# A change to a kernel

A Trainium2 kernel in raw Bass. Each change is traced through the code before it is run; then its result is given, and at the end why.

## The inputs

From the reference program:

~~~python
D_MODEL = 1024
BATCH = 1
SEQ = 256
DEPTH = 2
BLOCK = 128
EPS = 1e-6
ROPE_BASE = 10000.0
MLA_HEADS = 8
MLA_NOPE = 64
MLA_ROPE = 32
MLA_V = 64
MLA_Q_RANK = 384
MLA_KV_RANK = 256
RET_HEADS = 8
RET_DK = 64
RET_DV = 128
SWA_HEADS = 16
SWA_KV_HEADS = 2
SWA_DIM = 64
WINDOW = 128
SB_HEADS = 8
SB_DIM = 64
D_FF = 3584
N_EXPERTS = 8
TOP_K = 2
MOE_BLOCK = 256
AB_SPLITS = (MLA_Q_RANK, MLA_KV_RANK, MLA_ROPE, RET_HEADS * RET_DK, RET_HEADS * RET_DK, RET_HEADS * RET_DV, RET_HEADS * RET_DV)
AB_IN = sum(AB_SPLITS)
AB_MIX = MLA_HEADS * MLA_V + RET_HEADS * RET_DV
CD_SPLITS = (SWA_HEADS * SWA_DIM, SWA_KV_HEADS * SWA_DIM, SWA_KV_HEADS * SWA_DIM, SB_HEADS * SB_DIM, SB_HEADS * SB_DIM, SB_HEADS * SB_DIM)
CD_IN = sum(CD_SPLITS)
CD_MIX = SWA_HEADS * SWA_DIM + SB_HEADS * SB_DIM
kernel_name = "hybrid_mla_retention_swa_stickbreak_moe"
_drawn_inputs = setup_inputs
def setup_inputs(seed: int = 0) -> dict:
    key = jax.random.key(seed)
    ks = iter(jax.random.split(key, 32))
    NE = (DEPTH + 1) // 2
    NO = DEPTH // 2
    def w(shape, fan_in):
        return jax.random.normal(next(ks), shape, jnp.float32) * (fan_in ** -0.5)
    def gain(shape):
        return 1.0 + 0.02 * jax.random.normal(next(ks), shape, jnp.float32)
    return {
        'x': jax.random.normal(next(ks), (BATCH, SEQ, D_MODEL), jnp.float32),
        'ab_norm': gain((NE, D_MODEL)),
        'ab_w_in': w((NE, D_MODEL, AB_IN), D_MODEL),
        'mla_q_norm': gain((NE, MLA_Q_RANK)),
        'mla_w_uq': w((NE, MLA_Q_RANK, MLA_HEADS * (MLA_NOPE + MLA_ROPE)), MLA_Q_RANK),
        'mla_kv_norm': gain((NE, MLA_KV_RANK)),
        'mla_w_ukv': w((NE, MLA_KV_RANK, MLA_HEADS * (MLA_NOPE + MLA_V)), MLA_KV_RANK),
        'ret_gn': gain((NE, RET_HEADS * RET_DV)),
        'ab_w_out': w((NE, AB_MIX, D_MODEL), AB_MIX),
        'ffn_norm': gain((NE, D_MODEL)),
        'ffn_w_gate': w((NE, D_MODEL, D_FF), D_MODEL),
        'ffn_w_up': w((NE, D_MODEL, D_FF), D_MODEL),
        'ffn_w_down': w((NE, D_FF, D_MODEL), D_FF),
        'cd_norm': gain((NO, D_MODEL)),
        'cd_w_in': w((NO, D_MODEL, CD_IN), D_MODEL),
        'swa_sinks': 0.5 * jax.random.normal(next(ks), (NO, SWA_HEADS), jnp.float32),
        'cd_w_out': w((NO, CD_MIX, D_MODEL), CD_MIX),
        'moe_norm': gain((NO, D_MODEL)),
        'moe_router': w((NO, D_MODEL, N_EXPERTS), D_MODEL),
        'moe_w_gate': w((NO, N_EXPERTS, D_MODEL, D_FF), D_MODEL),
        'moe_w_up': w((NO, N_EXPERTS, D_MODEL, D_FF), D_MODEL),
        'moe_w_down': w((NO, N_EXPERTS, D_FF, D_MODEL), D_FF),
        'final_norm': gain((D_MODEL,)),
    }
def setup_inputs(seed=0):
    import zlib
    import numpy as np
    out = dict(_drawn_inputs(seed))
    spreads = {}
    factors = {'mla_q_norm': 8.0,
     'mla_kv_norm': 3.275,
     'ret_gn': 3.955,
     'cd_norm': 3.147,
     'swa_sinks': 26.665,
     'final_norm': 7.989,
     'ffn_norm': 3.0,
     'moe_norm': 4.513}
    for name, (base, spread) in spreads.items():
        noise = np.random.default_rng([zlib.crc32(name.encode()), seed]).standard_normal(out[name].shape)
        drawn = base * np.exp(spread * noise) if base else spread * noise
        out[name] = __import__('jax').numpy.asarray(drawn.astype(out[name].dtype))
    for name, factor in factors.items():
        out[name] = (out[name] * factor).astype(out[name].dtype)
    return out
~~~

## The kernel

This version passes the check below. Parts that the changes do not touch are left out, as marked.

~~~python
from contextlib import ExitStack
import concourse.bass as bass
from concourse import mybir
F32 = mybir.dt.float32
F32R = mybir.dt.float32r
I32 = mybir.dt.int32
U32 = mybir.dt.uint32
ALU = mybir.AluOpType
ACT = mybir.ActivationFunctionType
AX = mybir.AxisListType.X
P = 128
TB = 2
D = 1024
KD = D // P
# ... lines 15 to 26 left out
KM = MIX // P
FF = 3584
FC = 512
NFC = FF // FC
# ... lines 31 to 33 left out
UNIT = 1024
NBUF = 4
SLOT = 2048
SLOT_BYTES = SLOT * 4
U_AB_IN = 0
U_AB_OUT = U_AB_IN + AB_UNITS
U_FFN = U_AB_OUT + KM
U_CD_IN = U_FFN + 12 * NFC
# ... lines 42 to 44 left out
MOE_SLOTS = 14
def moe_items():
    items = [("g", 0), ("u", 0)]
    for c in range(1, NFC):
        items += [("g", c), ("u", c), ("d", c - 1)]
    return items + [("d", NFC - 1)]
CONST_WIDTHS = dict(
# ... lines 52 to 60 left out
def trunk(nc, x, consts, decay_t, ab_w_in, w_uq, w_ukv, ab_w_out, f_gate, f_up, f_down,
          cd_w_in, cd_w_out, router, m_gate, m_up, m_down, moe_gain, final_gain, out):
    with ExitStack() as ctx:
        base = 16640
        def place(name, shape, dt=F32, at=None):
            return nc.alloc_sbuf_tensor_at(name, shape, dt, offset=base + at)[tuple(slice(None) for _ in shape)]
        H_AT, XN_AT, XT_AT, SPLIT_AT = 0, 8192, 16384, 32768
        RING_AT = SPLIT_AT + 32768
        CONST_BYTES = 4 * NCONST
        CONST_OFF = RING_AT + 7 * SLOT_BYTES
        ARENA = CONST_OFF + (CONST_BYTES + 63) // 64 * 64 + 1024
        SMALL = ARENA - 1024
        RINGB_AT = (229344 - base - 7 * SLOT_BYTES) // 64 * 64
        assert RINGB_AT >= ARENA + 19968, (RINGB_AT, ARENA)
        h = place("h", [P, TB, D], at=H_AT)
        xn = place("xn", [P, TB, D], at=XN_AT)
        xT_hi = place("xT_hi", [P, KD, 256], F32R, at=XT_AT)
        xT_lo = place("xT_lo", [P, KD, 256], F32R, at=XT_AT + 8192)
        xT32 = place("xT32", [P, KD, 256], at=XT_AT)
        w_hi = place("w_hi", [P, NBUF, UNIT], F32R, at=SPLIT_AT)
        w_lo = place("w_lo", [P, NBUF, UNIT], F32R, at=SPLIT_AT + 16384)
        ring = [place(f"ring{s}", [P, SLOT], at=RING_AT + s * SLOT_BYTES) for s in range(7)]
        ring += [place(f"ring{s + 7}", [P, SLOT], at=RINGB_AT + s * SLOT_BYTES) for s in range(7)]
        cst = place("cst", [P, NCONST], at=CONST_OFF)
        small = place("small", [P, 256], at=SMALL)
        def const(name, a=0, b=None):
            o = CONST_AT[name]
            return cst[:, o + a:o + (CONST_WIDTHS[name] if b is None else b)]
        qT = place("qT", [P, MLA_H, 256], at=ARENA)
        kT = place("kT", [P, MLA_H, 256], at=ARENA + 8192)
        rT = place("rT", [P, 8, 256], at=ARENA + 16384)
        vh = place("vh", [P, TB, 512], at=ARENA + 24576)
        rope_t = place("rope_t", [P, 1024], at=ARENA + 28672)
        s_sb = [place(f"s_sb{i}", [P, 384], at=ARENA + 32768 + 1536 * i) for i in range(2)]
# ... lines 95 to 103 left out
        lat_q = place("lat_q", [P, TB, 384], at=ARENA + 60672)
        rqk = place("rqk", [P, TB, 1024], at=ARENA + 58368)
        rg = place("rg", [P, TB, 1024], at=ARENA + 58368)
        qh = place("qh", [P, TB, 768], at=ARENA + 66560)
        mix = place("mix", [P, TB, 1024], at=ARENA + 66560)
        gn_t = place("gn_t", [P, 256], at=ARENA + 74752)
        assert ARENA + 77056 <= 229344 - base
        decay = place("decay", [P, RET_H, 256], at=RING_AT + 5 * SLOT_BYTES)
        rqk_raw = place("rqk_raw", [P, TB, 1024], at=XN_AT)
# ... lines 113 to 118 stand in the diff
        fT_last_lo = place("fT_last_lo", [P, 4, 256], F32R, at=ARENA + 16384)
        cT = place("cT", [P, 18, 256], at=ARENA)
        kdup = place("kdup", [P, TB, 256], at=ARENA + 18432)
        L1_AT = RINGB_AT
        sq1 = place("sq1", [P, TB, 1024], at=L1_AT)
        bqk1 = place("bqk1", [P, TB, 1024], at=L1_AT + 8192)
        s_sb1 = [place(f"s_sb1{i}", [P, 386], at=L1_AT + 16384 + 1600 * i) for i in range(2)]
        p_sb1 = [place(f"p_sb1{i}", [P, 386], at=L1_AT + 19584 + 1600 * i) for i in range(2)]
        sv1 = place("sv1", [P, TB, 128], at=L1_AT + 22784)
# ... lines 128 to 133 left out
        mixT1_lo_sb = place("mixT1_lo_sb", [P, 4, 256], F32R, at=XT_AT)
        xe_hi = place("xe_hi", [P, KD, CAP], F32R, at=XT_AT)
        xe_lo = place("xe_lo", [P, KD, CAP], F32R, at=XT_AT + 8192)
        eh = [place(f"eh{i}", [P, FC], at=ARENA + 2048 * i) for i in range(2)]
        hT_hi = [place(f"hT_hi{i}", [P, 4, CAP], F32R, at=(ARENA + 4096, XT_AT + 4096)[i]) for i in range(2)]
        hT_lo = [place(f"hT_lo{i}", [P, 4, CAP], F32R, at=(ARENA + 6144, XT_AT + 6144)[i]) for i in range(2)]
        squares = place("squares", [P, D], at=XT_AT)
        g_moe_row = place("g_moe_row", [P, D], at=XT_AT + 12288)
        y_hi = place("y_hi", [P, D], F32R, at=ARENA + 8192)
        y_rows = place("y_rows", [P, D], at=ARENA + 8192)
        xe_rows = place("xe_rows", [P, D], at=XT_AT + 12288)
        y_lo = place("y_lo", [P, D], F32R, at=XT_AT + 12288)
# ... lines 146 to 159 left out
        router_sb = place("router_sb", [P, KD, NE], at=SMALL + 768)
# ... lines 161 to 164 left out
        pb = [ctx.enter_context(nc.psum_tensor(f"bank{i}", [P, 512], F32))[:, :] for i in range(8)]
        def sem(name):
            return ctx.enter_context(nc.semaphore(name))
        slot_full = [sem(f"slot_full{s}") for s in range(MOE_SLOTS)]
        hi_ready, split_ready, unit_used = (sem(n) for n in ("hi_ready", "split_ready", "unit_used"))
        dve_step, act_step = sem("dve_step"), sem("act_step")
        tables_in = sem("tables_in")
        consts_in, x_in, decay_in, router_in, gain_in, g_moe_in, rows_scaled, out_done = (
            sem(n) for n in ("consts_in", "x_in", "decay_in", "router_in", "gain_in", "g_moe_in", "rows_scaled",
                             "out_done"))
        sq_done, rms_done, rstd_done, xn_done, xT_banked, xT_hi_done, xT_done, h_done = (
            sem(n) for n in ("sq_done", "rms_done", "rstd_done", "xn_done", "xT_banked", "xT_hi_done",
                             "xT_done", "h_done"))
        ab_evac = sem("ab_evac")
        mla_p = sem("mla_p")
        mix_done, mixT_banked, mixT_hi_done, mixT_done, outp_banked = (
            sem(n) for n in ("mix_done", "mixT_banked", "mixT_hi_done", "mixT_done", "outp_banked"))
        lat_rms, lat_inverse, lat_banked, latT_done, qkv_banked, qh_done, kvh_done, nope_done, qrope_done, \
            kcat_done, rqk_done, q_banked, k_banked, r_banked, qT_done, kT_done, rT_done, silu_rg = (
                sem(n) for n in ("lat_rms", "lat_inverse", "lat_banked", "latT_done", "qkv_banked", "qh_done",
                                 "kvh_done", "nope_done", "qrope_done", "kcat_done", "rqk_done", "q_banked",
                                 "k_banked", "r_banked", "qT_done", "kT_done", "rT_done", "silu_rg"))
        s_banked, nm_done, exp_done, pT_banked, pT_done, pv_done = (
            sem(n) for n in ("s_banked", "nm_done", "exp_done", "pT_banked", "pT_done", "pv_done"))
# ... lines 189 to 196 stand in the diff
            sem(n) for n in ("z_banked", "ln_done", "sp_done", "acc_banked", "t_done", "a_done",
                             "sb_pv"))
        logits_banked, shifted, exp_logits, sel_done, pos_banked, count_done = (
            sem(n) for n in ("logits_banked", "shifted", "exp_logits", "sel_done", "pos_banked", "count_done",))
        pick_done, y_scaled, pickT_done = (sem(n) for n in ("pick_done", "y_scaled", "pickT_done"))
        rows_banked, spare_done, rows_done, row_ready, gates_done = (
            sem(n) for n in ("rows_banked", "spare_done", "rows_done", "row_ready", "gates_done"))
        h_out, xn_out, rows_in, added, row_free, h_back = (
            sem(n) for n in ("h_out", "xn_out", "rows_in", "added", "row_free", "h_back"))
        gather_banked, gather_hi, gathered, pgt_banked, e_silu, e_prod, h_banked, hT_done, hT_lo_done, y_done, \
            sc_banked, sc_done = (
                sem("e_" + n) for n in ("gather_banked", "gather_hi", "gathered", "pgt_banked", "silu", "prod",
                                        "h_banked", "hT", "hT_lo", "y", "sc_banked", "sc_done"))
        posm = rt[:, 0:16].rearrange("p (e t) -> p e t", t=TB)
        class Steps:
            def __init__(self, sem, eng=None):
                self.sem, self.n, self.eng = sem, 0, eng
            def __call__(self, ins):
                self.n += 1
                ins.then_inc(self.sem, 1)
            def settle(self):
                self.eng.wait_ge(self.sem, self.n)
        vs, as_ = Steps(dve_step), Steps(act_step)
        def f32(ap):
            return ap.bitcast(F32)
        def bc(ap, n, at=1):
# ... lines 223 to 225 left out
        def mm3(out_, a_hi, a_lo, b_hi, b_lo, first, last, **kw):
            nc.tensor.matmul(out_, a_hi, b_hi, start=first, stop=False, **kw)
            nc.tensor.matmul(out_, a_hi, b_lo, start=False, stop=False, **kw)
            return nc.tensor.matmul(out_, a_lo, b_hi, start=False, stop=last, **kw)
        def hi_unit(act, src, buf, width, full, unit):
            act.wait_ge(*full)
            act.wait_ge(unit_used, unit + 1)
            nc.scalar.activation(w_hi[:, buf, 0:width], src, ACT.Copy).then_inc(hi_ready, 1)
        def lo_unit(dve, src, buf, width, unit):
            dve.wait_ge(hi_ready, unit + 1)
            nc.vector.tensor_tensor(w_lo[:, buf, 0:width], src, f32(w_hi[:, buf, 0:width]),
                                    ALU.subtract).then_inc(split_ready, 1)
# ... lines 238 to 248 left out
        def turned_act(act, use, gain, dst):
            for k in range(KD):
                act.wait_ge(xT_banked, 4 * use + k // 2 + 1)
                nc.scalar.activation(dst[:, k, :], norm_bank(use, k), ACT.Copy,
                                     scale=const(gain, k, k + 1)).then_inc(xT_hi_done, 1)
        def turned_dve(dve, use, gain):
            for k in range(KD):
                dve.wait_ge(xT_hi_done, KD * use + (k // 2) * 2 + 2)
                nc.vector.scalar_tensor_tensor(
                    out=xT_lo[:, k, :], in0=norm_bank(use, k), scalar=const(gain, k, k + 1),
                    in1=f32(xT_hi[:, k, :]), op0=ALU.mult, op1=ALU.subtract).then_inc(xT_done, 1)
        def norm_bank(use, k):
            return pb[{2: (2, 3, 4, 6), 3: (6, 7, 2, 3)}.get(use, (4, 5, 6, 7))[k // 2]][:, (k % 2) * 256:(k % 2) * 256 + 256]
        def norm_pe(pe, use):
# ... lines 263 to 265 left out
            for k in range(KD):
# ... lines 267 to 276 left out
        def add_to_h(banks, by_block):
            order = [(tb, n) for tb in range(TB) for n in range(2)]
            for tb, n in order if by_block else sorted(order, key=lambda o: o[1]):
                w = slice(n * 512, n * 512 + 512)
                nc.vector.tensor_tensor(h[:, tb, w], h[:, tb, w], pb[banks[2 * tb + n]], ALU.add).then_inc(h_done, 1)
# ... lines 282 to 296 left out
        def ab_load(sp, c, half):
# ... lines 298 to 300 left out
            sp.dma_start(ring[s][:, 0:4 * w].rearrange("p (k n) -> p k n", k=4), src).then_inc(slot_full[s], 16)
# ... lines 302 to 330 left out
        def l0_act(act):
            def evac(c):
                act.wait_ge(unit_used, 4 * c + 4 + NBUF)
# ... lines 334 to 375 left out
            def r_turned(r):
                act.wait_ge(r_banked, r + 1)
                nc.scalar.activation(rT[:, 2 * r:2 * r + 2, :].rearrange("p h t -> p (h t)"), pb[RT_BANK],
                                     ACT.Copy).then_inc(rT_done, 1)
# ... lines 380 to 387 left out
            def turned_copy(i):
# ... lines 389 to 391 left out
                nc.scalar.activation(pT_sb[i % 2], pb[MLA_PT][:, 0:384], ACT.Copy).then_inc(pT_done, 1)
            def mixed_hi(k):
# ... lines 394 to 397 left out
                if k == 4:
                    act.wait_ge(unit_used, AB_UNITS + NBUF)
# ... lines 400 to 444 left out
        def l0_dve(dve):
# ... lines 446 to 496 left out
            def normalised(i):
# ... lines 498 to 502 left out
                nc.vector.tensor_scalar(p[:, P:384], p[:, P:384], r[:, 1:2], None, ALU.mult).then_inc(mla_p, 1)
            def mixed_lo(k):
                dve.wait_ge(mixT_hi_done, k + 1 if k < 4 else (k | 1) + 1)
                nc.vector.scalar_tensor_tensor(out=mixT_part(k, mla_lo, ret_lo), in0=mixT_bank(k),
                                               scalar=const("g_mix", k, k + 1), in1=f32(mixT_part(k, mla_hi, ret_hi)),
                                               op0=ALU.mult, op1=ALU.subtract).then_inc(mixT_done, 1)
            def decayed(i):
# ... lines 510 to 515 left out
                nc.vector.tensor_tensor(a[:, 0:256], z[:, 0:256], decay[:, i, :], ALU.mult).then_inc(ret_decayed, 1)
                nc.vector.tensor_tensor(a[:, 256:384], z[:, 256:384], decay[:, i, 0:P],
                                        ALU.mult).then_inc(ret_decayed, 1)
# ... lines 519 to 586 left out
            dve.wait_ge(unit_used, U_AB_OUT + KM + NBUF)
            add_to_h([0, 2, 1, 3], True)
        def l0_pe(pe):
            def project(d):
                c, u = d // 4, d % 4
                w = AB_CHUNKS[c][1]
                pe.wait_ge(split_ready, d + 1)
                if c == 0:
                    pe.wait_ge(xT_done, 2 * u + 2)
# ... lines 596 to 603 left out
                ins.then_inc(unit_used, 1)
            def output(d):
                k = d - AB_UNITS
                pe.wait_ge(split_ready, d + 1)
# ... lines 608 to 616 left out
                ins.then_inc(unit_used, 1)
# ... lines 618 to 625 left out
            def keys_values(tb):
                pe.wait_ge(latT_done, 1)
                pe.wait_ge(slot_full[6], 16)
# ... lines 629 to 634 left out
            def queries(tb):
                pe.wait_ge(latT_done, 2)
                pe.wait_ge(kvh_done, 2)
                for nh in range(2):
                    pe.wait_ge(slot_full[4 + nh], 16)
# ... lines 640 to 765 left out
        def cd_load(sp, j):
# ... lines 767 to 771 left out
            sp.dma_start(ring[s][:, :].rearrange("p (k n) -> p k n", n=width), src).then_inc(slot_full[s], 16)
        def out1_load(sp, i):
# ... lines 774 to 776 left out
            sp.dma_start(ring[s].rearrange("p (k n) -> p k n", k=4), src).then_inc(slot_full[s], 16)
# ... lines 778 to 799 left out
        def l1_act(act):
            def evac(c):
                act.wait_ge(unit_used, U_CD_IN + CHUNK_END[c] + NBUF)
# ... lines 803 to 827 left out
            def turned_copy(i):
# ... lines 829 to 831 left out
                nc.scalar.activation(pT_sb1[i % 2], pb[PT_BANK][:, 0:384], ACT.Copy).then_inc(pT_done, 1)
            def mixed_hi(k):
# ... lines 834 to 837 left out
                nc.scalar.activation(mixT1_hi[:, k, :], mixT1_bank(k), ACT.Copy).then_inc(mixT_hi_done, 1)
# ... lines 839 to 882 left out
        def l1_dve(dve):
# ... lines 884 to 905 left out
            def normalised(i):
# ... lines 907 to 911 left out
                nc.vector.tensor_scalar(p[:, 129:385], p[:, 129:385], r[:, 1:2], None, ALU.mult).then_inc(p_done, 1)
            def mixed_lo(k):
                dve.wait_ge(mixT_hi_done, KM + k + 1)
                nc.vector.tensor_tensor(mixT1_lo(k), mixT1_bank(k), f32(mixT1_hi[:, k, :]),
                                        ALU.subtract).then_inc(mixT_done, 1)
            def softplus(j):
# ... lines 918 to 922 left out
                nc.vector.tensor_tensor(v, v, bc(const("before"), 2), ALU.mult).then_inc(sp_done, 1)
            def masked(j):
# ... lines 925 to 927 left out
                nc.vector.tensor_tensor(sb_a[j % 3], pb[Z_BANKS[j % 2]][:, 0:384], const("sb_neg"),
                                        ALU.add).then_inc(t_done, 1)
# ... lines 930 to 956 left out
            for n in range(2):
                dve.wait_ge(unit_used, U_CD_OUT + KM - 1 + n + NBUF)
                for tb in range(TB):
                    w = slice(n * 512, n * 512 + 512)
                    nc.vector.tensor_tensor(h[:, tb, w], h[:, tb, w], pb[OUT1_BANKS[n][tb]], ALU.add).then_inc(h_done, 1)
        def l1_pe(pe):
            def project(d):
                pe.wait_ge(split_ready, U_CD_IN + d + 1)
# ... lines 965 to 968 left out
                if d in (0, 1):
                    pe.wait_ge(xT_done, 2 * KD + 4 * d + 4)
# ... lines 971 to 983 left out
                ins.then_inc(unit_used, 1)
            def output(d):
                n, kp = OUT1_ORDER[d - CD_UNITS]
                buf = (U_CD_IN + d) % NBUF
                pe.wait_ge(split_ready, U_CD_IN + d + 1)
# ... lines 989 to 1000 left out
                ins.then_inc(unit_used, 1)
# ... lines 1002 to 1035 left out
            def z_scores(j):
# ... lines 1037 to 1040 left out
                nc.tensor.matmul(z[:, 0:256], k[:, 0:P], q[:, 0:256], start=True, stop=False,
                                 skip_group_check=True)
                nc.tensor.matmul(z[:, 256:384], k[:, P:256], q[:, P:256], start=False, stop=False,
                                 skip_group_check=True).then_inc(z_banked, 1)
            def log_after(j):
                pe.wait_ge(sp_done, j + 1)
                z, sp_ = pb[Z_BANKS[j % 2]], sb_sp[j % 3]
                nc.tensor.matmul(z[:, 0:256], const("incl"), sp_[:, 0:256], start=False, stop=False,
                                 skip_group_check=True)
                nc.tensor.matmul(z[:, P:256], const("negones"), sp_[:, 256:384], start=False, stop=False,
                                 skip_group_check=True)
                nc.tensor.matmul(z[:, 256:384], const("incl"), sp_[:, 256:384], start=False, stop=True,
                                 skip_group_check=True).then_inc(acc_banked, 1)
# ... lines 1054 to 1109 left out
        def f_unit(kind, c):
            if kind == "d":
                return U_FFN + 8 + 12 * c + 4
            return U_FFN + 8 + 12 * (c - 1) + (0 if kind == "g" else 8)
        F_SLOT = dict(g=0, u=2, d=4)
        F_BEFORE = dict(g=5, u=5, d=1)
        def f_src(kind, half, u):
            return ring[F_SLOT[kind] + half][:, u * UNIT:u * UNIT + UNIT]
        def f_load(sp, kind, c, half):
            s = F_SLOT[kind] + half
            if kind == "d":
                dst = ring[s].rearrange("p (k n) -> p k n", k=2)
                src = f_down[0, bass.ds(c * FC + half * 256, 256), :].rearrange("(k p) n -> p k n", p=P)
            else:
                dst = ring[s].rearrange("p (k n) -> p k n", k=4)
# ... lines 1125 to 1151 stand in the diff
            for t in range(4):
                pe.wait_ge(split_ready, first + t + 1)
                for tb in range(TB):
                    for n in range(2):
                        w, tk = slice(n * 512, n * 512 + 512), slice(tb * P, tb * P + P)
# ... lines 1157 to 1214 stand in the diff
                d_lo(dve, d)
            dve.wait_ge(unit_used, U_CD_IN + NBUF)
            add_to_h([4, 5, 6, 7], False)
        def ffn_pe(pe):
# ... lines 1219 to 1225 stand in the diff
                f_gate_up(pe, "u", c, f_unit("u", c))
# ... lines 1227 to 1233 stand in the diff
            f_down_pe(pe, G_LAST + 8, False, False)
            pe.wait_ge(f_lo_done, 2 * NFC + 2)
            f_down_pe(pe, G_LAST + 12, False, True, fT_last_hi, fT_last_lo)
        items = moe_items()
        plan = [(kind, c, half) for kind, c in items for half in range(2)]
        UPE = 2 * len(plan)
        SC_BANKS = (6, 7, 2, 3)
        m_slot = [(m + 7) % MOE_SLOTS for m in range(len(plan))]
        M_BEFORE = [loaded[s] for s in range(MOE_SLOTS)]
        def m_loaded(m, q):
            s = m_slot[m]
            return slot_full[s], 16 * (3 * q + (M_BEFORE[s] + m // MOE_SLOTS + 1))
        def m_done(m, q):
            return split_ready, UPE * q + (U_MOE + 2 * m + 2)
        def m_used(kind, c, q):
            return unit_used, UPE * q + (U_MOE + 4 * items.index((kind, c)) + 4 + NBUF)
        def m_load(sp, m, e):
            kind, c, half = plan[m]
            s = m_slot[m]
            if kind == "d":
                dst = ring[s].rearrange("p (k n) -> p k n", k=2)
                src = m_down[0, bass.ds(e, 1), c * FC + half * 256:c * FC + half * 256 + 256, :].rearrange(
                    "e (k p) n -> p (e k) n", p=P)
            else:
                dst = ring[s].rearrange("p (k n) -> p k n", k=4)
                w = m_gate if kind == "g" else m_up
                src = w[0, bass.ds(e, 1), half * 512:half * 512 + 512, c * FC:c * FC + FC].rearrange(
                    "e (k p) n -> p (e k) n", p=P)
            sp.dma_start(dst, src).then_inc(slot_full[s], 16)
# ... lines 1263 to 1284 left out
        def m_src(m, u):
            return ring[m_slot[m]][:, u * UNIT:u * UNIT + UNIT]
        def m_units(item):
            n0 = 4 * items.index(item)
            return [(n // 2, n % 2, n, (U_MOE + n) % NBUF) for n in range(n0, n0 + 4)]
        def m_hi(act, item, q, units=slice(0, 4)):
            for m, u, n, buf in m_units(item)[units]:
                hi_unit(act, m_src(m, u), buf, UNIT, m_loaded(m, q), UPE * q + (U_MOE + n))
        def m_lo(dve, item, q, units=slice(0, 4)):
            for m, u, n, buf in m_units(item)[units]:
                lo_unit(dve, m_src(m, u), buf, UNIT, UPE * q + (U_MOE + n))
        LAST = NFC - 1
        def gather_act(act, r, q):
            act.wait_ge(gather_banked, 2 * q + (r + 1))
            nc.scalar.activation(xe_hi[:, 4 * r:4 * r + 4, :].rearrange("p k t -> p (k t)"), pb[2 + r],
                                 ACT.Copy).then_inc(gather_hi, 1)
        def gather_dve(dve, r, q):
            dve.wait_ge(gather_hi, 2 * q + (r + 1))
            nc.vector.tensor_tensor(xe_lo[:, 4 * r:4 * r + 4, :].rearrange("p k t -> p (k t)"), pb[2 + r],
                                    f32(xe_hi[:, 4 * r:4 * r + 4, :].rearrange("p k t -> p (k t)")),
                                    ALU.subtract).then_inc(gathered, 1)
        def gather_pe(pe, r):
            for kk in range(4):
                k = 4 * r + kk
                for tb in range(TB):
                    ins = nc.tensor.matmul(pb[2 + r][:, kk * P:kk * P + P], xn[:, tb, k * P:k * P + P],
                                           pick[:, tb, :], start=tb == 0, stop=tb == 1)
            ins.then_inc(gather_banked, 1)
        def turn_rows(pe, r):
            for kk in range(4):
                k = 4 * r + kk
                ins = nc.tensor.transpose(pb[2 + r][:, kk * P:kk * P + P], xe_rows[:, k * P:k * P + P],
# ... lines 1317 to 1330 left out
        def rows_dve(dve, e, q, part):
            dve.wait_ge(rows_banked, q + 1)
            found = pb[7][:, 0:1]
            nc.vector.tensor_scalar(spare_row, found, 0.0, const("spare"), ALU.is_equal, ALU.mult).then_inc(spare_done, 1)
# ... lines 1335 to 1337 left out
            nc.vector.scalar_tensor_tensor(out=row_next, in0=found, scalar=-1.0, in1=spare_row, op0=ALU.add,
                                           op1=ALU.add).then_inc(rows_done, 1)
        def moe_gp(gp, part):
# ... lines 1341 to 1349 left out
            for q in range(q0, q0 + NE - 1):
# ... lines 1351 to 1358 left out
                gp.indirect_dma_start(out=h_rows, out_offset=bass.IndirectOffsetOnAxis(ap=row_to, axis=0),
                                      in_=y_rows, in_offset=None, compute_op=ALU.add).then_inc(added, 16)
                gp.wait_ge(added, 16 * (q - part + 1))
                gp.sem_inc(row_free, 1)
# ... lines 1363 to 1366 left out
        def moe_act(act, part):
            def silu_(c, q):
                act.wait_ge(*m_used("g", c, q))
                act.wait_ge(h_banked, 7 * q + max(c, 1))
                nc.scalar.activation(eh[c % 2], pb[2 * (c % 2)], ACT.Silu).then_inc(e_silu, 1)
            def turned(c, q):
# ... lines 1373 to 1375 left out
                else:
                    act.wait_ge(unit_used, UPE * q + (U_MOE + NBUF))
                nc.scalar.activation(hT_hi[c % 2].rearrange("p j t -> p (j t)"), pb[6], ACT.Copy).then_inc(hT_done, 1)
# ... lines 1379 to 1419 left out
        def moe_dve(dve, part):
            def product(c, q):
                dve.wait_ge(*m_used("u", c, q))
                dve.wait_ge(e_silu, 7 * q + (c + 1))
                nc.vector.tensor_tensor(eh[c % 2], eh[c % 2], pb[2 * (c % 2) + 1], ALU.mult).then_inc(e_prod, 1)
            def rest(c, q):
                dve.wait_ge(hT_done, 7 * q + (c + 1))
                nc.vector.tensor_tensor(hT_lo[c % 2].rearrange("p j t -> p (j t)"), pb[6],
                                        f32(hT_hi[c % 2].rearrange("p j t -> p (j t)")),
                                        ALU.subtract).then_inc(hT_lo_done, 1)
# ... lines 1430 to 1436 left out
            def add():
                dve.wait_ge(h_back, 16 * (part + 1))
                for s in range(4):
                    tb, w = s // 2, slice((s % 2) * 512, (s % 2) * 512 + 512)
                    dve.wait_ge(sc_banked, 4 * part + (s + 1))
                    nc.vector.tensor_tensor(h[:, tb, w], h[:, tb, w], pb[SC_BANKS[s]], ALU.add).then_inc(sc_done, 1)
# ... lines 1443 to 1496 left out
        def moe_pe(pe, part):
            def gate_up(kind, c, q):
                bank = pb[2 * (c % 2) + (kind == "u")]
                for m, u, n, buf in m_units((kind, c)):
                    pe.wait_ge(split_ready, UPE * q + (U_MOE + n + 1))
# ... lines 1502 to 1506 left out
                    ins.then_inc(unit_used, 1)
# ... lines 1508 to 1515 left out
            def down(c, q, units=slice(0, 4)):
# ... lines 1517 to 1519 left out
                for m, u, n, buf in m_units(("d", c))[units]:
                    t = 2 * plan[m][2] + u
                    pe.wait_ge(split_ready, UPE * q + (U_MOE + n + 1))
# ... lines 1523 to 1526 left out
                    ins.then_inc(unit_used, 1)
# ... lines 1528 to 1565 left out
            def first(q):
# ... lines 1567 to 1590 left out
        def route_pe(pe):
            pe.wait_ge(router_in, 16)
            for k in range(KD):
                pe.wait_ge(xT_hi_done, 3 * KD + k + 1)
# ... lines 1595 to 1610 left out
        def route_dve(dve):
            for k in range(KD):
                dve.wait_ge(xT_banked, 12 + k // 2 + 1)
                nc.vector.tensor_scalar(xT32[:, k, :], norm_bank(3, k), const("g_moe", k, k + 1), None,
                                        ALU.mult).then_inc(xT_hi_done, 1)
# ... lines 1616 to 1630 left out
            for tb in range(TB):
                e2 = eq[:, 64 * tb:64 * tb + 64]
                vs(nc.vector.tensor_tensor(e2, e2, const("lower8"), ALU.mult))
                nc.vector.tensor_scalar(shf[:, tb * NE:tb * NE + NE], lg[:, tb * NE:tb * NE + NE],
                                        lmax[:, tb:tb + 1], None, ALU.subtract).then_inc(shifted, 1)
            vs.settle()
            vs(nc.vector.tensor_tensor(gt, gt, eq, ALU.add))
            vs.settle()
            vs(nc.vector.tensor_reduce(rank, gt.rearrange("p (j i) -> p j i", i=NE), AX, ALU.add))
# ... lines 1640 to 1642 left out
            for tb in range(TB):
                nc.vector.scalar_tensor_tensor(out=xn[:, tb, :], in0=h[:, tb, :], scalar=rstd[:, tb:tb + 1],
                                               in1=g_moe_row, op0=ALU.mult, op1=ALU.mult).then_inc(rows_scaled, 1)
            dve.wait_ge(sel_done, 1)
            dve.wait_ge(pos_banked, 1)
            vs(nc.vector.scalar_tensor_tensor(out=pos1, in0=pb[5][:, 0:16], scalar=1.0, in1=sel, op0=ALU.add,
                                              op1=ALU.mult))
            vs(nc.vector.tensor_reduce(cmax, pb[5][:, 16:24], AX, ALU.max))
            vs.settle()
            for tb in range(TB):
                vs(nc.vector.tensor_scalar(posm[:, 0:NE, tb], pos1[:, tb * NE:tb * NE + NE], -1.0, None, ALU.add))
# ... lines 1654 to 1657 left out
        def gates(dve):
            dve.wait_ge(exp_logits, 1)
            vs(nc.vector.tensor_tensor(num, ex, sel, ALU.mult))
            vs.settle()
            vs(nc.vector.tensor_reduce(den, num.rearrange("p (t e) -> p t e", e=NE), AX, ALU.add))
# ... lines 1663 to 1665 left out
            for tb in range(TB):
                vs(nc.vector.tensor_scalar(tok_gate[:, tb, 1:NE + 1], num[:, tb * NE:tb * NE + NE],
                                           rden[:, tb:tb + 1], None, ALU.mult))
# ... lines 1669 to 1675 left out
        def _(sp):
# ... lines 1677 to 1682 left out
            sp.dma_start(ring[6].rearrange("p (k n) -> p k n", k=2),
                         w_ukv[0].rearrange("(k p) n -> p k n", p=P)).then_inc(slot_full[6], 16)
            for nh in range(2):
                sp.dma_start(ring[4 + nh][:, 0:1152].rearrange("p (k n) -> p k n", k=3),
                             w_uq[0].rearrange("(k p) n -> p k n", p=P)[:, :, nh * 384:nh * 384 + 384]).then_inc(
                                 slot_full[4 + nh], 16)
            sp.dma_start(router_sb, router[0].rearrange("(k p) e -> p k e", p=P)).then_inc(router_in, 16)
            for c in range(2, 6):
                for half in range(2):
                    sp.wait_ge(split_ready, 4 * (c - 2) + 2 * half + 2)
# ... lines 1693 to 1696 left out
            for c in range(6, 8):
                for half in range(2):
                    sp.wait_ge(split_ready, 4 * (c - 2) + 2 * half + 2)
                    ab_load(sp, c, half)
            for i in range(1, 5):
                sp.wait_ge(split_ready, 24 + 2 * i)
                out_load(sp, i)
            sp.wait_ge(split_ready, U_AB_OUT + 2)
            out_load(sp, 5)
            for kind, i0 in (("g", 1), ("u", 3)):
                for half in range(2):
                    sp.wait_ge(split_ready, U_AB_OUT + 2 * (i0 + half) + 2)
                    f_load(sp, kind, 0, half)
            sp.wait_ge(ret_decayed, 2 * RET_H)
# ... lines 1711 to 1727 stand in the diff
                f_load(sp, "d", NFC - 1, half)
            for half in range(2):
                sp.wait_ge(split_ready, G_LAST + 12 + 2 * half + 2)
                cd_load(sp, 5 + half)
            for j in range(4):
                sp.wait_ge(split_ready, U_CD_IN + 2 + 2 * j)
                cd_load(sp, 7 + j)
            for i in range(KM // 2):
                sp.wait_ge(split_ready, U_CD_IN + 10 + 2 * i)
# ... lines 1737 to 1742 left out
            sp.wait_ge(split_ready, U_CD_OUT)
            m_load(sp, m_slot.index(2), 0)
            sp.wait_ge(unit_used, U_CD_OUT + NBUF)
            sp.dma_start(g_moe_row, moe_gain).then_inc(g_moe_in, 16)
            sp.wait_ge(split_ready, U_CD_OUT + 2)
# ... lines 1748 to 1750 left out
            for s, last in ((4, 5), (5, 6), (6, 8)):
                sp.wait_ge(split_ready, U_CD_OUT + last)
# ... lines 1753 to 1756 left out
            for s, last in ((0, 11), (1, 12)):
                sp.wait_ge(split_ready, U_CD_OUT + last)
# ... lines 1759 to 1766 left out
        def _(act):
# ... lines 1768 to 1770 left out
            turned_act(act, 0, "g_ab", xT_hi)
# ... lines 1772 to 1774 left out
            f_hi(act, "g", 0, U_FFN, range(3))
            sums_of_squares(act, 1, True)
            turned_act(act, 1, "g_ffn", xT_hi)
# ... lines 1778 to 1780 left out
            turned_act(act, 2, "g_cd", xT_hi)
# ... lines 1782 to 1795 left out
        def _(pe):
            pe.sem_inc(unit_used, NBUF)
            pe.sem_inc(h_banked, 1)
            norm_pe(pe, 0)
            l0_pe(pe)
            norm_pe(pe, 1)
            ffn_pe(pe)
            norm_pe(pe, 2)
            l1_pe(pe)
            norm_pe(pe, 3)
            route_pe(pe)
            overflow(pe, moe_pe, moe_pe(pe, 0))
        @block.vector
# ... lines 1809 to 1814 stand in the diff
            dve.sem_inc(row_free, 1)
            dve.wait_ge(x_in, 16)
            dve.wait_ge(consts_in, 16)
            turned_dve(dve, 0, "g_ab")
            for d in range(3):
                l0_lo(dve, d)
            l0_dve(dve)
            inverse_rms(dve, 1)
            dve.wait_ge(rstd_done, 2)
            for tb in range(TB):
                nc.vector.tensor_scalar(xn[:, tb, :], h[:, tb, :], rstd[:, tb:tb + 1], None,
                                        ALU.mult).then_inc(xn_done, 1)
# ... lines 1827 to 1833 left out
            for tb in range(TB):
# ... lines 1835 to 1837 left out
                nc.vector.scalar_tensor_tensor(out=xn[:, tb, :], in0=h[:, tb, :], scalar=rstd[:, tb:tb + 1],
                                               in1=fgain, op0=ALU.mult, op1=ALU.mult).then_inc(xn_done, 1)
# ... lines 1840 to 1877 left out
def kernel(**inputs):
# ... lines 1879 to 1893 left out
    given = dict(x=a["x"], consts=consts, decay=decay, ab_w_in=a["ab_w_in"], w_uq=a["mla_w_uq"],
# ... lines 1895 to 1907 left out
~~~

## The check

Each version is built for the chip and then run in the instruction-level simulator with its race detector on. The run must end, and the outputs must be finite and agree with the reference within bounds. A version can fail by a data race, a semaphore race, a deadlock, NaN or inf, wrong values, a read of memory that it has not written, or a refusal by the build. The simulator fills memory that was never written with NaN and refuses most reads of bytes that still belong to an earlier tile.

## Change 1, to the kernel above

~~~diff
--- before.py
+++ after.py
@@ -113,6 +113,10 @@
         ret_hi = place("ret_hi", [P, 8, 256], F32R, at=XT_AT)
         ret_lo = place("ret_lo", [P, 8, 256], F32R, at=XT_AT + 8192)
         fg = place("fg", [P, 4, 256], at=ARENA)
+        fu = [place(f"fu{i}", [P, 256], at=ARENA + 20480 + 1024 * i) for i in range(2)]
+        f_ring = dict(g=place("f_ring_g", [P, KD, FC], at=RING_AT),
+                      u=place("f_ring_u", [P, KD, FC], at=RING_AT + 2 * SLOT_BYTES))
+        xT_both = place("xT_both", [P, 2, KD, 256], F32R, at=XT_AT)
         fT_hi = place("fT_hi", [P, 4, 256], F32R, at=ARENA + 4096)
         fT_lo = place("fT_lo", [P, 4, 256], F32R, at=ARENA + 8192)
         fT_last_hi = place("fT_last_hi", [P, 4, 256], F32R, at=ARENA + 12288)
@@ -189,8 +193,9 @@
         mla_out = sem("mla_out")
         ret_banked, ret_decayed, ret_out, gn_var, gn_sd, gn_out = (
             sem(n) for n in ("ret_banked", "ret_decayed", "ret_out", "gn_var", "gn_sd", "gn_out"))
-        f_silu, f_prod, f_hi_done, f_lo_done = (
-            sem(n) for n in ("f_silu", "f_prod", "f_hi_done", "f_lo_done"))
+        f_silu, f_prod, f_hi_done, f_lo_done, f_gsum, f_usum, f_gpart, f_upart = (
+            sem(n) for n in ("f_silu", "f_prod", "f_hi_done", "f_lo_done", "f_gsum", "f_usum", "f_gpart",
+                             "f_upart"))
         cd_evac, cT_banked, cT_act, cT_dve, p_done = (
             sem(n) for n in ("cd_evac", "cT_banked", "cT_act", "cT_dve", "p_done"))
         z_banked, ln_done, sp_done, acc_banked, t_done, a_done, sb_pv = (
@@ -1125,27 +1130,44 @@
                 w = f_gate if kind == "g" else f_up
                 src = w[0, half * 512:half * 512 + 512, bass.ds(c * FC, FC)].rearrange("(k p) n -> p k n", p=P)
             sp.dma_start(dst, src).then_inc(slot_full[s], 16)
+        def f_block(kind, j):
+            return f_ring[kind][:, :, j * P:j * P + P]
+        def f_split(w, u):
+            return w[:, u, :].rearrange("p (k n) -> p k n", k=KD)
         def f_hi(act, kind, c, first, units=range(4)):
             for u in units:
-                s = F_SLOT[kind] + u // 2
-                hi_unit(act, f_src(kind, u // 2, u % 2), u, UNIT, (slot_full[s], 16 * (F_BEFORE[kind] + c + 1)),
-                        first + u)
+                if kind == "d":
+                    s = F_SLOT[kind] + u // 2
+                    hi_unit(act, f_src(kind, u // 2, u % 2), u, UNIT, (slot_full[s], 16 * (F_BEFORE[kind] + c + 1)),
+                            first + u)
+                    continue
+                for half in range(2):
+                    act.wait_ge(slot_full[F_SLOT[kind] + half], 16 * (F_BEFORE[kind] + c + 1))
+                act.wait_ge(unit_used, first + u + 1)
+                nc.scalar.activation(f_split(w_hi, u), f_block(kind, u), ACT.Copy).then_inc(hi_ready, 1)
         def f_lo(dve, kind, first, units=range(4)):
             for u in units:
-                lo_unit(dve, f_src(kind, u // 2, u % 2), u, UNIT, first + u)
+                if kind == "d":
+                    lo_unit(dve, f_src(kind, u // 2, u % 2), u, UNIT, first + u)
+                    continue
+                dve.wait_ge(hi_ready, first + u + 1)
+                nc.vector.tensor_tensor(f_split(w_lo, u), f_block(kind, u), f32(f_split(w_hi, u)),
+                                        ALU.subtract).then_inc(split_ready, 1)
         def f_gate_up(pe, kind, c, first):
-            b0 = 0 if kind == "g" else 2
-            for u in range(4):
-                pe.wait_ge(split_ready, first + u + 1)
-                if kind == "g":
-                    pe.wait_ge(xT_done, KD + 2 * u + 2)
-                for kk in range(2):
-                    k = 2 * u + kk
-                    for j in range(4):
-                        w = slice(kk * 512 + j * P, kk * 512 + j * P + P)
-                        ins = mm3(pb[b0 + j // 2][:, (j % 2) * 256:(j % 2) * 256 + 256], w_hi[:, u, w],
-                                  w_lo[:, u, w], xT_hi[:, k, :], xT_lo[:, k, :], k == 0 and j % 2 == 0,
-                                  k == KD - 1, skip_group_check=True)
+            for j in range(4):
+                pe.wait_ge(split_ready, first + j + 1)
+                if kind == "u":
+                    pe.wait_ge(f_gsum, 4 * c + (j + 1))
+                elif not (isinstance(c, int) and c == 0):
+                    pe.wait_ge(f_usum, 4 * (c - 1) + (j + 1))
+                for k in range(KD):
+                    if isinstance(c, int) and c == 0 and kind == "g" and j == 0:
+                        pe.wait_ge(xT_done, KD + k + 1)
+                    w = slice(k * P, k * P + P)
+                    nc.tensor.matmul(pb[j], w_hi[:, j, w], xT_both[:, :, k, :], start=k == 0, stop=False,
+                                     skip_group_check=True)
+                    ins = nc.tensor.matmul(pb[j][:, 0:256], w_lo[:, j, w], xT_hi[:, k, :], start=False,
+                                           stop=k == KD - 1, skip_group_check=True)
                 ins.then_inc(unit_used, 1)
         G_LAST = U_FFN + 8 + 12 * (NFC - 2)
         def f_down_pe(pe, first, start, stop, fT_hi=fT_hi, fT_lo=fT_lo):
@@ -1157,58 +1179,86 @@
                         ins = mm3(pb[4 + 2 * tb + n], fT_hi[:, t, tk], fT_lo[:, t, tk], w_hi[:, t, w],
                                   w_lo[:, t, w], start and t == 0, stop and t == 3, skip_group_check=True)
                 ins.then_inc(unit_used, 1)
-        def f_silu_act(act, c, g_end):
-            act.wait_ge(unit_used, g_end + NBUF)
+        def f_silu_act(act, c, j):
+            act.wait_ge(f_gsum, 4 * c + (j + 1))
+            nc.scalar.activation(fg[:, j, :], fg[:, j, :], ACT.Silu).then_inc(f_silu, 1)
+        def f_gate_part(act, c, j, unit):
+            act.wait_ge(unit_used, unit + (1 + NBUF))
             act.wait_ge(f_lo_done, 2 * c + 2)
-            for b in range(2):
-                nc.scalar.activation(fg[:, 2 * b:2 * b + 2, :].rearrange("p j t -> p (j t)"), pb[b],
-                                     ACT.Silu).then_inc(f_silu, 1)
+            nc.scalar.activation(fg[:, j, :], pb[j][:, 256:512], ACT.Copy).then_inc(f_gpart, 1)
+        def f_up_part(act, c, j, unit):
+            act.wait_ge(unit_used, unit + (1 + NBUF))
+            act.wait_ge(f_prod, 4 * c + (j + 1))
+            nc.scalar.activation(fu[j % 2], pb[j][:, 256:512], ACT.Copy).then_inc(f_upart, 1)
         def f_round(act, c):
-            act.wait_ge(f_prod, 2 * c + 2)
+            act.wait_ge(f_prod, 4 * c + 6)
             nc.scalar.activation(fT_last_hi if isinstance(c, int) and c == NFC - 1 else fT_hi, fg, ACT.Copy).then_inc(f_hi_done, 1)
-        def f_prod_dve(dve, c, u_end):
-            dve.wait_ge(unit_used, u_end + NBUF)
-            for b in range(2):
-                dve.wait_ge(f_silu, 2 * c + b + 1)
-                v = fg[:, 2 * b:2 * b + 2, :].rearrange("p j t -> p (j t)")
-                nc.vector.tensor_tensor(v, v, pb[2 + b], ALU.mult).then_inc(f_prod, 1)
+        def f_gate_sum(dve, c, j):
+            dve.wait_ge(f_gpart, 4 * c + (j + 1))
+            nc.vector.tensor_tensor(fg[:, j, :], pb[j][:, 0:256], fg[:, j, :], ALU.add).then_inc(f_gsum, 1)
+        def f_prod_dve(dve, c, j):
+            dve.wait_ge(f_upart, 4 * c + (j + 1))
+            nc.vector.tensor_tensor(fu[j % 2], pb[j][:, 0:256], fu[j % 2], ALU.add).then_inc(f_usum, 1)
+            dve.wait_ge(f_usum, 4 * c + (j + 1))
+            dve.wait_ge(f_silu, 4 * c + (j + 1))
+            nc.vector.tensor_tensor(fg[:, j, :], fg[:, j, :], fu[j % 2], ALU.mult).then_inc(f_prod, 1)
         def f_rest(dve, c):
             dve.wait_ge(f_hi_done, c + 1)
             hi_, lo_ = (fT_last_hi, fT_last_lo) if isinstance(c, int) and c == NFC - 1 else (fT_hi, fT_lo)
             nc.vector.tensor_tensor(lo_, fg, f32(hi_), ALU.subtract).then_inc(f_lo_done, 2)
         def ffn_act(act):
             f_hi(act, "g", 0, U_FFN, [3])
-            f_hi(act, "u", 0, U_FFN + 4)
-            f_silu_act(act, 0, U_FFN + 4)
+            for j in range(4):
+                f_gate_part(act, 0, j, U_FFN + j)
+                f_hi(act, "u", 0, U_FFN + 4, [j])
+                f_silu_act(act, 0, j)
             with act.Fori(1, NFC - 1) as c:
-                f_hi(act, "g", c, f_unit("g", c))
+                for j in range(4):
+                    f_up_part(act, c - 1, j, f_unit("g", c) + (j - 4))
+                    f_hi(act, "g", c, f_unit("g", c), [j])
                 f_round(act, c - 1)
-                f_hi(act, "d", c - 1, f_unit("d", c - 1))
-                f_silu_act(act, c, f_unit("g", c) + 4)
+                for j in range(4):
+                    f_gate_part(act, c, j, f_unit("g", c) + j)
+                    f_hi(act, "d", c - 1, f_unit("d", c - 1), [j])
+                    f_silu_act(act, c, j)
                 f_hi(act, "u", c, f_unit("u", c))
-            f_hi(act, "g", NFC - 1, G_LAST)
+            for j in range(4):
+                f_up_part(act, NFC - 2, j, G_LAST + (j - 4))
+                f_hi(act, "g", NFC - 1, G_LAST, [j])
             f_round(act, NFC - 2)
-            f_hi(act, "u", NFC - 1, G_LAST + 4)
-            f_silu_act(act, NFC - 1, G_LAST + 4)
-            f_hi(act, "d", NFC - 2, G_LAST + 8)
+            for j in range(4):
+                f_gate_part(act, NFC - 1, j, G_LAST + j)
+                f_hi(act, "u", NFC - 1, G_LAST + 4, [j])
+                f_silu_act(act, NFC - 1, j)
+            for j in range(4):
+                f_up_part(act, NFC - 1, j, G_LAST + 4 + j)
+                f_hi(act, "d", NFC - 2, G_LAST + 8, [j])
             f_round(act, NFC - 1)
             f_hi(act, "d", NFC - 1, G_LAST + 12)
         def ffn_dve(dve):
             f_lo(dve, "g", U_FFN, [3])
-            f_lo(dve, "u", U_FFN + 4)
+            for j in range(4):
+                f_gate_sum(dve, 0, j)
+                f_lo(dve, "u", U_FFN + 4, [j])
             with dve.Fori(1, NFC - 1) as c:
-                f_lo(dve, "g", f_unit("g", c))
-                f_prod_dve(dve, c - 1, f_unit("g", c))
+                for j in range(4):
+                    f_prod_dve(dve, c - 1, j)
+                    f_lo(dve, "g", f_unit("g", c), [j])
                 f_rest(dve, c - 1)
-                f_lo(dve, "d", f_unit("d", c - 1))
+                for j in range(4):
+                    f_gate_sum(dve, c, j)
+                    f_lo(dve, "d", f_unit("d", c - 1), [j])
                 f_lo(dve, "u", f_unit("u", c))
-            f_lo(dve, "g", G_LAST)
-            f_prod_dve(dve, NFC - 2, G_LAST)
+            for j in range(4):
+                f_prod_dve(dve, NFC - 2, j)
+                f_lo(dve, "g", G_LAST, [j])
             f_rest(dve, NFC - 2)
-            f_lo(dve, "u", G_LAST + 4)
-            f_lo(dve, "d", G_LAST + 8, range(3))
-            f_prod_dve(dve, NFC - 1, G_LAST + 8)
-            f_lo(dve, "d", G_LAST + 8, [3])
+            for j in range(4):
+                f_gate_sum(dve, NFC - 1, j)
+                f_lo(dve, "u", G_LAST + 4, [j])
+            for j in range(4):
+                f_prod_dve(dve, NFC - 1, j)
+                f_lo(dve, "d", G_LAST + 8, [j])
             f_rest(dve, NFC - 1)
             f_lo(dve, "d", G_LAST + 12)
             for d in range(3):
@@ -1219,7 +1269,6 @@
             f_gate_up(pe, "g", 0, U_FFN)
             f_gate_up(pe, "u", 0, U_FFN + 4)
             def middle(c, start):
-                pe.wait_ge(f_silu, 2 * c)
                 f_gate_up(pe, "g", c, f_unit("g", c))
                 pe.wait_ge(f_lo_done, 2 * c + 2)
                 f_down_pe(pe, f_unit("d", c - 1), start, False)
@@ -1227,7 +1276,6 @@
             middle(1, True)
             with pe.Fori(2, NFC - 1) as c:
                 middle(c, False)
-            pe.wait_ge(f_silu, 2 * (NFC - 1))
             f_gate_up(pe, "g", NFC - 1, G_LAST)
             pe.wait_ge(f_lo_done, 2 * NFC)
             f_gate_up(pe, "u", NFC - 1, G_LAST + 4)
@@ -1711,17 +1759,17 @@
             for kind in "gdu":
                 for half in range(2):
                     if kind != "d":
-                        sp.wait_ge(split_ready, {"g": U_FFN, "u": U_FFN + 4}[kind] + 2 * half + 2)
+                        sp.wait_ge(split_ready, {"g": U_FFN, "u": U_FFN + 4}[kind] + 4)
                     f_load(sp, kind, 0 if kind == "d" else 1, half)
             with sp.Fori(2, NFC) as c:
                 for kind in "gdu":
                     cc = c - 1 if kind == "d" else c
                     for half in range(2):
-                        sp.wait_ge(split_ready, f_unit(kind, cc - 1) + (2 * half + 2))
+                        sp.wait_ge(split_ready, f_unit(kind, cc - 1) + (2 * half + 2 if kind == "d" else 4))
                         f_load(sp, kind, cc, half)
             cd_load(sp, 0)
             for j in range(4):
-                sp.wait_ge(split_ready, G_LAST + 2 * j + 2)
+                sp.wait_ge(split_ready, G_LAST + 4 * (j // 2) + 4)
                 cd_load(sp, 1 + j)
             for half in range(2):
                 sp.wait_ge(split_ready, G_LAST + 8 + 2 * half + 2)
@@ -1809,6 +1857,7 @@
         def _(dve):
             vs.eng = dve
             dve.sem_inc(f_lo_done, 2)
+            dve.sem_inc(f_prod, 2)
             dve.sem_inc(e_prod, 1)
             dve.sem_inc(sc_done, 4)
             dve.sem_inc(y_scaled, 2)
~~~

### Trace

**Step 1. The hunks, in order.**
- Placements: `fu` (2 × 1024 B at ARENA+20480), `f_ring` views over ring slots 0-1 and 2-3, and `xT_both` over `xT_hi`/`xT_lo`.
- Semaphores: `f_gsum`, `f_usum`, `f_gpart`, `f_upart`.
- `f_hi`/`f_lo`: gate and up units become column blocks of 128 over all 8 k, instead of two k rows of 512.
- `f_gate_up`: output block j takes the whole of bank j (0-3). Columns 0-255 hold hi·hi plus lo·hi, and columns 256-511 hold hi·lo. Gate and up share the banks.
- `f_silu_act`, `f_gate_part`, `f_up_part`, `f_round`, `f_gate_sum`, `f_prod_dve`: a new evacuation in two halves.
- `ffn_act`, `ffn_dve`: per-block interleaving.
- `ffn_pe`: both `f_silu` waits are removed.
- SP: slots 0-3 are released by full-unit counts.
- Vector start: `f_prod` is incremented by 2.

**Step 2. Do the views name the right bytes?** `f_load` writes ring slot s as `(k n)`, k=4, n=512, with `half` choosing k 0-3 or 4-7. A slot is 8192 B, so `f_ring` [8, 512] fp32 (16384 B) covers two adjacent slots in exactly that order. `f_block` picks [P, 8, 128]; `f_split` lays it out as k*128+n, and the matmul reads `slice(k * P, k * P + P)`. These agree. `xT_both` has row size 8·256·4 = 8192, so index 1 starts at XT_AT+8192, which is `xT_lo`.

**Step 3. Is `fu` on live bytes?** `fT_last_lo` ends at ARENA+16384+4096 = ARENA+20480, where `fu` begins. `rT` covers it in layer 0, but the first `fu` write waits on an up unit, which follows layer 0's h and norm. RINGB_AT is (229344-16640-57344)//64*64 = 155328, and the assert guarantees only ARENA+19968 below it, so `fu` may reach into ring 7 or `sq1`. `sq1` belongs to layer 1, and its inputs depend on h after the feed-forward. The first printed `m_load` waits for `U_CD_OUT`. The slot choice inside `cd_load` is left out; loads 1-6 have waits that match slots 0-5. No printed line puts data there during the feed-forward.

**Step 4. Accumulation in a bank.** At k=0 the w_hi matmul has `start=True` over all 512 columns, setting them; w_lo then adds into 0-255 with `start=False`. No other group opens in that bank until the next use. The Trainium skill's PSUM page says that start clears a whole bank's bits, and here one group owns the bank, where the old code had two. 512 fp32 columns are one bank and the moving limit. The moving AP is [P, 2, 256] against a [P, 512] output: equal element count and a legal multi-dim step; the Trainium skill does not say that the dims must match.

**Step 5. Bank handover.** PE finishes gate j; ACT waits `unit + (1 + NBUF)`, exactly that unit's increment given the initial 4. ACT copies columns 256-511. DVE waits `f_gpart` before reading 0-255, so the two readers of one bank are ordered. Up j waits `f_gsum >= 4c+j+1`, which follows both reads. Next gate j waits `f_usum >= 4(c-1)+j+1`, after `f_upart`. Gate 0 has no such wait: banks 0-3 were last read by `add_to_h`, and `xT_done >= KD+1` follows h. This covers the removed `f_silu` waits. `xT_done` at j=0 runs through k=7, giving all 16, so later blocks need none.

**Step 6. Counts on `fu` and `fg`.** `f_prod` starts at 2. `f_up_part(c, j)` waits 4c+j+1. For c=0: j=0 needs 1, j=1 needs 2, both met; j=2 needs 3, product 0, the previous user of `fu[0]`. For c=1, j=0: 5, three products, through block 2 of c=0, again the last user of `fu[0]`. `f_round(c)` waits 4c+6 = 2+4(c+1), all products. At c=6 that is 30 = 2+28. `f_gate_part(c)` waits `f_lo_done` 2c+2: initial 2 plus 2 per finished `f_rest`, so `f_rest(c-1)` has read `fg`.

Same-engine reads: the product reads `fu` after `dve.wait_ge(f_usum, 4 * c + (j + 1))`, and `fg` after ACT's silu, itself after `f_gsum`. `f_rest` waits `f_hi_done`, which follows every product.

**Step 7. `fT_hi` overwritten while PE reads it?** One old protection was `f_prod_dve`'s unit wait, now gone. In iteration c, ACT first runs `f_up_part(c-1, 3)`, waiting for unit f_unit("g",c)-1, the last of u(c-1). The d(c-2) units precede it, so `f_round(c-1)` is safe. `fT_lo` follows through `f_hi_done`.

**Step 8. Does the interleaving deadlock?** Prologue: ACT `f_gate_part(0,0)` needs PE unit U_FFN; `f_hi` u[0] needs the same unit (U_FFN+5); silu needs DVE's `f_gate_sum(0,0)`, which needs only `f_gpart`. DVE's `f_lo` u[0] needs that `f_hi`. Gate 1 on PE needs nothing further.

c=1: ACT `f_up_part(0,0)` needs up unit U_FFN+4, whose `f_gsum` and split are done. `f_hi` g[0] needs that unit too. DVE takes product 0, then `f_lo` g[0]. After block 3, ACT rounds on `f_prod` 6 while DVE finishes `f_lo` g[3] and reaches `f_rest`. PE gate 1 waits `f_usum` 1-4, given. Then gate part and d units alternate: `f_hi` d[j] needs unit_used f_unit("d",0)+j+1, i.e. unit g(1) j done, the same event. PE enters the down block with `f_lo_done` 4. u(1) follows d units. A middle trip, c=3, shifts every number by 12 units and 4 blocks.

End: units are g at G_LAST, u at +4, d at +8 and +12. `f_up_part(NFC-2)` uses G_LAST-4+j, which is u(5). `f_up_part(6)` uses G_LAST+4+j; `f_hi` d[j] at G_LAST+8+j needs the same unit. DVE mirrors with products then `f_lo` d. PE's `f_lo_done` 14 is `f_rest(5)`: reached before up 6. No cycle appears.

**Step 9. Ring release.** Each block now reads both halves. `f_hi` waits both `slot_full` counts, and early gate units find both loads issued on `U_AB_OUT` counts 4 and 6, well before U_FFN. SP now waits 4 units for g and u, so no block is still reading. `cd_load` 1-2 wait G_LAST+4, and 3-4 wait G_LAST+8, matching slots 0-1 and 2-3. SP's waits rise in g, d, u unit order, so SP cannot block itself.

**Step 10. Operands.** ACT copies PSUM to fp32 SBUF. DVE has one PSUM input per instruction. `f32(f_split(w_hi, u))` is a bitcast of a [P,8,128] view, fp32 width both ways. Silu now acts after the complete sum. The three product terms are the old ones, so values agree up to summation order.

**Step 11. Weighing.** No fault was found. The riskiest new access is PE's reuse of banks 0-3 for up straight after gate; `pe.wait_ge(f_gsum, 4 * c + (j + 1))` closes it. The remaining doubts are the builder's view of the [P,2,256] moving operand and the unseen slot lines. The forecast is a pass.

Verdict before the run: it passes the check (chance of passing: 86 in 100).

### Result

The version read memory that it had not written, or went out of bounds.

~~~text
RuntimeError: Attempt to read data for sbuf tensor f_ring_g_102 (id: 59) accessed memory that's potentially conflicting with
  - ring0_56 (line 66, 
~~~

## Trying a fix

The message, cut after `(line 66,`, refuses a read through `f_ring_g_102` of bytes conflicting with `ring0_56`. `f_load` writes gate weights through `ring[s]`; the change's `f_block` then reads them through `f_ring`, a separate placement at the same address. Step 2 proved that the addresses agree, but the check also asks which tensor holds the bytes, and `f_ring_g` was never written. Two more places have the slip: `f_ring_u` over slots 2 and 3, and `xT_both`, which PE reads although `turned_act` and `turned_dve` write `xT_hi` and `xT_lo`. A repair must have writer and reader name one tensor. Redirecting only `f_load` would leave `xT_both` and a mixture of owners in the ring, so each shared area becomes one tensor with slices.

~~~diff
--- before.py
+++ after.py
@@ -75,10 +75,12 @@
         h = place("h", [P, TB, D], at=H_AT)
         xn = place("xn", [P, TB, D], at=XN_AT)
-        xT_hi = place("xT_hi", [P, KD, 256], F32R, at=XT_AT)
-        xT_lo = place("xT_lo", [P, KD, 256], F32R, at=XT_AT + 8192)
+        xT_both = place("xT_both", [P, 2, KD, 256], F32R, at=XT_AT)
+        xT_hi, xT_lo = xT_both[:, 0, :, :], xT_both[:, 1, :, :]
         xT32 = place("xT32", [P, KD, 256], at=XT_AT)
         w_hi = place("w_hi", [P, NBUF, UNIT], F32R, at=SPLIT_AT)
         w_lo = place("w_lo", [P, NBUF, UNIT], F32R, at=SPLIT_AT + 16384)
-        ring = [place(f"ring{s}", [P, SLOT], at=RING_AT + s * SLOT_BYTES) for s in range(7)]
+        ring_pair = [place(f"ring_pair{i}", [P, 2 * SLOT], at=RING_AT + 2 * i * SLOT_BYTES) for i in range(2)]
+        ring = [ring_pair[s // 2][:, (s % 2) * SLOT:(s % 2) * SLOT + SLOT] for s in range(4)]
+        ring += [place(f"ring{s}", [P, SLOT], at=RING_AT + s * SLOT_BYTES) for s in range(4, 7)]
         ring += [place(f"ring{s + 7}", [P, SLOT], at=RINGB_AT + s * SLOT_BYTES) for s in range(7)]
         cst = place("cst", [P, NCONST], at=CONST_OFF)
@@ -115,7 +117,6 @@
         fg = place("fg", [P, 4, 256], at=ARENA)
         fu = [place(f"fu{i}", [P, 256], at=ARENA + 20480 + 1024 * i) for i in range(2)]
-        f_ring = dict(g=place("f_ring_g", [P, KD, FC], at=RING_AT),
-                      u=place("f_ring_u", [P, KD, FC], at=RING_AT + 2 * SLOT_BYTES))
-        xT_both = place("xT_both", [P, 2, KD, 256], F32R, at=XT_AT)
+        f_ring = dict(g=ring_pair[0].rearrange("p (k n) -> p k n", k=KD),
+                      u=ring_pair[1].rearrange("p (k n) -> p k n", k=KD))
         fT_hi = place("fT_hi", [P, 4, 256], F32R, at=ARENA + 4096)
         fT_lo = place("fT_lo", [P, 4, 256], F32R, at=ARENA + 8192)
~~~

Loads and block reads now name `ring_pair0` or `ring_pair1`, and both halves of the moving operand belong to `xT_both`, so these reads no longer cross tensors. Addresses, sizes, the order of the 14 ring entries and all counts stay. New risk lies in left-out uses of slices with a longer row, and in other placements that overlap part of the larger tensors. A later race or value fault could still have been hidden; a pass is likely. Chance of passing: 80 in 100.

The patched version passed the check.

The run confirms that the patched version passes, `xT_both` included; the patched version was not run on a chip. The patch satisfies only the check's ownership rule: addresses, waits and arithmetic are those of the change, so the program does the same as before. It gives up no overlap and no part of the change. No run tested the `ring_pair` and `xT_both` hunks separately. The printed lines show no further place to mend.

## Why change 1 failed

The rule comes from the check and the message: most reads of bytes that still belong to another tile are refused, and ownership goes by tensor, not address. In the kernel before, `f_src` read the same `ring[...]` tensors that the loads wrote, and the matmuls read `xT_hi` and `xT_lo` under the names that wrote them.

On a chip the addresses and layout match and `slot_full` orders load before read, so by the code only the checker objects to these reads; the repair satisfies its ownership rule and changes no address. A chip run is not run.

The trace in hindsight. Step 2 went wrong: "Do the views name the right bytes?" compared offsets and strides and concluded "These agree". It took equal addresses to be enough, although the check's text names the ownership of bytes and the printed code showed separate `place` calls. Asking who writes `f_ring_g` under that name has the answer nobody in the printed lines.

Step 11 then put the main risk on the handover of banks 0-3 and forecast a pass, which the run refuted. Step 9 ordered the ring loads correctly, but that order does not transfer ownership between tensors. The patched version passed with the counts of steps 5, 6 and 9 unchanged.

Step 8's "12 units and 4 blocks" is the shift of one trip; from its c=1 to c=3 the shift is 24 units and 8 blocks, which does not change its result.

To carry over. When a change reads existing SBUF bytes through a newly placed overlapping tensor, check that the last write of those bytes before each read is under that same tensor; matching offsets and semaphores do not satisfy a checker that tracks ownership by tensor. A slice or rearrange of the written tensor does.
